# A change to a kernel

A Trainium2 kernel in Tile. Each change is traced through the code before it is run; then its result is given, and at the end why.

## The inputs

From the reference program:

~~~python
D_MODEL = 1024
BATCH = 1
SEQ = 512
DEPTH = 1
NSA_HEADS = 8
NSA_KV_HEADS = 2
NSA_HEAD_DIM = 64
NSA_GROUP = NSA_HEADS // NSA_KV_HEADS
NSA_WIDTH = NSA_HEADS * NSA_HEAD_DIM
CMP_BLOCK = 32
CMP_STRIDE = 16
SLC_BLOCK = 64
SLC_TOPK = 16
WINDOW = 512
Q_BLOCK = 128
FORCE_SCORE = 1e4
NEG_INF = -1e30
RWKV_HEADS = 8
RWKV_HEAD_DIM = 64
RWKV_WIDTH = RWKV_HEADS * RWKV_HEAD_DIM
DECAY_RANK = 64
ICLR_RANK = 64
VRES_RANK = 32
GATE_RANK = 128
LNX_EPS = 1e-5 * RWKV_HEAD_DIM
D_FF = 2816
CONV_WIDTH = 3
EPS = 1e-6
NSA_Q_COLS = NSA_WIDTH
NSA_KV_COLS = NSA_KV_HEADS * NSA_HEAD_DIM
NSA_GATE_COLS = NSA_HEADS * 3
RWKV_SPLITS = (RWKV_WIDTH, RWKV_WIDTH, RWKV_WIDTH, DECAY_RANK, ICLR_RANK, GATE_RANK)
RWKV_COLS = sum(RWKV_SPLITS)
MERGE_COLS = 2 * D_MODEL
IN_SPLITS = (NSA_Q_COLS, NSA_KV_COLS, NSA_KV_COLS, NSA_KV_COLS, NSA_KV_COLS, NSA_KV_COLS, NSA_KV_COLS, NSA_GATE_COLS, RWKV_COLS, MERGE_COLS)
IN_COLS = sum(IN_SPLITS)
N_ATT_GROUPS = 3
ATT_HEADS_PER_GROUP = 4
def setup_inputs(seed=0):
    out = dict(first_inputs(seed))
    for name, value in second_inputs(seed + 1).items():
        if name != "x":
            out[name + "_2"] = value
    return out
def setup_inputs(seed=0):
    import zlib
    import numpy as np
    out = dict(_drawn_inputs(seed))
    spreads = {}
    factors = {'qk_gain': 3.752,
     'rwkv_k_k': 14.975,
     'rwkv_ln_b': 3.709,
     'conv_b_2': 8.0,
     'mlstm_i_bias_2': 64.0,
     'ffn2_pre_g_2': 2.734,
     'ffn2_post_g_2': 3.935}
    for name, (base, spread) in spreads.items():
        noise = np.random.default_rng([zlib.crc32(name.encode()), seed]).standard_normal(out[name].shape)
        drawn = base * np.exp(spread * noise) if base else spread * noise
        out[name] = __import__('jax').numpy.asarray(drawn.astype(out[name].dtype))
    for name, factor in factors.items():
        out[name] = (out[name] * factor).astype(out[name].dtype)
    return out
~~~

## The kernel

This version passes the check below. Parts that the changes do not touch are left out, as marked.

~~~python
from contextlib import ExitStack
import numpy as np
import concourse.bass as bass
from concourse import mybir
F32 = mybir.dt.float32
F32R = mybir.dt.float32r
I32 = mybir.dt.int32
AF = mybir.ActivationFunctionType
ALU = mybir.AluOpType
AX = mybir.AxisListType
PSUM = bass.MemoryType.PSUM
DRAM = bass.MemoryType.DRAM
P = 128
T = 512
NT = 4
D = 1024
NK = 8
NEG = -1e30
NFF = 22
DECAY = float(np.float32(np.exp(np.float32(-0.5))))
W1_Q, W1_KC, W1_VC, W1_KS, W1_VS, W1_KW, W1_VW, W1_GL, W1_RW, W1_MG = (
    0, 512, 640, 768, 896, 1024, 1152, 1280, 1304, 3096)
W2_Q, W2_K, W2_V, W2_QK, W2_VM, W2_OM, W2_I, W2_F, W2_GA, W2_GM = (
    0, 1536, 3072, 4608, 6656, 7680, 8704, 8708, 8712, 9736)
def _rng(a, n=P):
    return np.arange(a, a + n)
def _weight_plan():
    plan = []
    def fm(name, cols, nk):
        for k in range(nk):
            plan.append((name, k, cols))
    def tm(name, c0, nk):
        for k in range(nk):
            plan.append((name, k, _rng(c0)))
            plan.append((name, k, _rng(c0 + P)))
# ... lines 36 to 38 left out
        for base in (4, 0, 8):
# ... lines 40 to 50 left out
    for m in range(NK):
        fm("w_out", _rng(m * P), NK)
    for m in range(NFF):
        fm("ffn_up", _rng(m * P), NK)
        fm("ffn_up", _rng(NFF * P + m * P), NK)
    for m in range(NK):
        fm("ffn_down", _rng(m * P), NFF)
    def swiglu(n):
        for m in range(NFF):
            fm(f"ffn{n}_w_gate_2", _rng(m * P), NK)
            fm(f"ffn{n}_w_up_2", _rng(m * P), NK)
        for m in range(NK):
            fm(f"ffn{n}_w_down_2", _rng(m * P), NFF)
    swiglu(1)
    for g in range(3):
        for base in (W2_Q, W2_K):
            for h in range(4):
                fm("w_in_2", _rng(base + (4 * g + h) * P), NK)
        for q in range(2):
            tm("w_in_2", W2_V + g * 512 + q * 256, NK)
    gates = -np.ones(P, int)
    gates[0:4] = _rng(W2_F, 4)
    gates[32:36] = _rng(W2_I, 4)
    fm("w_in_2", gates, NK)
# ... lines 75 to 78 left out
    for m in range(NK):
        fm("w_in_2", _rng(W2_OM + m * P), NK)
    for m in range(NK):
        fm("w_in_2", _rng(W2_GA + m * P), NK)
        fm("w_in_2", _rng(W2_GM + m * P), NK)
        fm("w_att_branch_2", _rng(m * P), 4)
        fm("w_mlstm_branch_2", _rng(m * P), NK)
    for m in range(NK):
        fm("w_out_2", _rng(m * P), NK)
    swiglu(2)
    return plan
_PLAN = _weight_plan()
NCH = (len(_PLAN) + 7) // 8
# ... lines 92 to 94 left out
    for s, (name, k, cols) in enumerate(_PLAN):
# ... lines 96 to 105 left out
def _vec_spec():
    names = [("norm_mix", 8), ("norm_ffn", 8), ("rwkv_mu", 14), ("rwkv_w0", 4), ("rwkv_a0", 4),
             ("rwkv_k_k", 4), ("rwkv_k_a", 4), ("rwkv_r_k", 4), ("qk_gain", 4), ("cmp_pe", 64),
             ("ffn_conv", 132), ("ffn1_pre_g_2", 8), ("ffn1_post_g_2", 8), ("mix_pre_g_2", 8),
             ("mix_post_g_2", 8), ("ffn2_pre_g_2", 8), ("ffn2_post_g_2", 8), ("conv_w_2", 64),
             ("conv_b_2", 16), ("mlstm_head_g_2", 8), ("if_bias", 1)]
    off, spec = 0, {}
    for n, c in names:
        spec[n] = (off, c)
        off += c
    return spec, off
_VEC, NVEC = _vec_spec()
def _pack_vecs(inp):
    out = np.zeros((P, NVEC), np.float32)
    def put(name, a):
        o, n = _VEC[name]
        out[:, o:o + n] = a.reshape(P, n)
    def col(a):
        return np.ascontiguousarray(a.reshape(-1, P).T)
# ... lines 125 to 141 left out
def _const_spec():
    names = [("ident", 128), ("pmask", 128), ("cmask", 128), ("g2mask", 128), ("rmask", 128),
             ("ones", 128), ("triu", 128), ("sel", 32), ("scan", 512), ("cadd", 128), ("cone", 128)]
    off, spec = 0, {}
    for n, c in names:
        spec[n] = (off, c)
        off += c
    return spec, off
_CST, NCST = _const_spec()
# ... lines 151 to 154 left out
    def put(name, a):
        o, n = _CST[name]
        out[:, o:o + n] = a
# ... lines 158 to 186 left out
    for g, dil in enumerate((1, 4, 16)):
# ... lines 188 to 215 left out
class Net:
    def __init__(self, tc, A, out, dbg=None, stop=None):
        self.tc, self.nc, self.A, self.out = tc, tc.nc, A, out
        self.dbg = dbg or {}
        self.stop = stop
        self.slot = 0
        self.cur = (-1, None, None)
        self.flip = 0
    def dump(self, name, ap):
        if name in self.dbg:
            d = self.dbg[name]
            if ap.dtype != F32:
                ap = ap.bitcast(F32)
            self.nc.sync.dma_start(d, ap)
    def vec(self, name, j=0, n=1):
        o, _ = _VEC[name]
        return self.vecs[:, o + j:o + j + n]
    def cst(self, name):
        o, n = _CST[name]
        return self.csts[:, o:o + n]
    def t(self, tag, bufs, shape=(P, T), dtype=F32):
        return self.ph.tile(list(shape), dtype, tag=tag, name=tag, bufs=bufs)
    def pool(self, name, space=None):
        kw = {} if space is None else {"space": space}
        return self.tc.tile_pool(name=name, bufs=1, reuse_waits="tile", **kw)
    def gx(self):
        return self.gp.tile([P, T], F32, tag="x", name="x", bufs=NK)
    def gsplit(self):
        return (self.gp.tile([P, T], F32R, tag="xh", name="xh", bufs=NK),
                self.gp.tile([P, T], F32R, tag="xl", name="xl", bufs=NK))
    def gt2(self, which, dtype=F32):
        return self.gp.tile([P, T], dtype, tag=which, name=which, bufs=NK)
    def tmp(self):
        return self.t(self.tmpt, self.ntmp)
    def stream(self, sm, tmp, ntmp):
        self.smt, self.tmpt, self.ntmp = sm, tmp, ntmp
    def small(self, n, tag, bufs=4):
        tag = f"{self.smt}_{tag}"
        return self.sp.tile([P, n], F32, tag=tag, name=tag, bufs=bufs)
    def ps(self, tag):
        tag = self.smt if tag == "sm" else tag
        return self.pp.tile([P, T], F32, tag=tag, name=tag, bufs=self.psb[tag])
    def next_slots(self, n=1):
        c, j = divmod(self.slot, 8)
        nc = self.nc
        if self.cur[0] != c:
            raw = self.wp.tile([P, 8 * P], F32, tag="wraw", name="wraw", bufs=2)
            nc.sync.dma_start(raw, self.A["wall"][c])
            hi = self.wp.tile([P, 8 * P], F32R, tag="whi", name="whi", bufs=2)
            lo = self.wp.tile([P, 8 * P], F32R, tag="wlo", name="wlo", bufs=2)
            nc.scalar.copy(hi, raw)
            nc.vector.tensor_tensor(lo, raw, hi.bitcast(F32), op=ALU.subtract)
            self.cur = (c, hi, lo)
        assert j + n <= 8
        self.slot += n
        _, hi, lo = self.cur
        return hi[:, j * P:(j + n) * P], lo[:, j * P:(j + n) * P]
    def linF(self, xs):
        nc = self.nc
        ps = self.ps("lin")
        n = len(xs)
        for k, (xh, xl) in enumerate(xs):
            wh, wl = self.next_slots()
            nc.tensor.matmul(ps, wh, xh, start=(k == 0), stop=False)
            nc.tensor.matmul(ps, wh, xl, start=False, stop=False)
            nc.tensor.matmul(ps, wl, xh, start=False, stop=(k == n - 1))
        return ps
    def linT(self, xs, sel, evac):
        nc = self.nc
        ws = [self.next_slots(2) for _ in xs]
        n = len(xs)
        for i in range(NT):
            ps = self.ps("lin")
            o = ps[:, 0:256]
            for k, (xh, xl) in enumerate(xs):
                wh, wl = ws[k]
                nc.tensor.matmul(o, sel(xh, i), wh, start=(k == 0), stop=False)
                nc.tensor.matmul(o, sel(xl, i), wh, start=False, stop=False)
                nc.tensor.matmul(o, sel(xh, i), wl, start=False, stop=(k == n - 1))
            evac(i, o)
    def evac(self, out, in_):
        self.flip ^= 1
        if self.flip:
            self.nc.scalar.copy(out, in_)
        else:
            self.nc.vector.tensor_copy(out, in_)
    def split(self, src, hi, lo):
        self.nc.scalar.copy(hi, src)
        self.nc.vector.tensor_tensor(lo, src, hi.bitcast(F32), op=ALU.subtract)
    def split_scaled(self, src, g, hi, lo):
        self.nc.scalar.activation(hi, src, AF.Copy, scale=g)
        self.nc.vector.scalar_tensor_tensor(lo, src, g, hi.bitcast(F32), op0=ALU.mult, op1=ALU.subtract)
    def rsqrt(self, a, tag="rsq"):
        nc = self.nc
        n = a.shape[-1]
        p = a.shape[0]
        y = self.small(n, tag + "y", 2)[:p]
        t = self.small(n, tag + "t", 2)[:p]
        nc.vector.tensor_scalar(y.bitcast(I32), a.bitcast(I32), -0.5, float(0x5F3759DF), op0=ALU.mult, op1=ALU.add)
        for k in range(3):
            nc.vector.tensor_tensor(t, y, y, op=ALU.mult)
            nc.vector.scalar_tensor_tensor(t, t, -0.5, a, op0=ALU.mult, op1=ALU.mult)
            nc.vector.scalar_tensor_tensor(a if k == 2 else y, t, 1.5, y, op0=ALU.add, op1=ALU.mult)
    def stat_add(self, acc, src, scale=1.0):
        nc = self.nc
        sq = self.tmp()
        nc.scalar.activation(sq, src, AF.Square, scale=scale)
        if acc is None:
            return sq
        nc.vector.tensor_tensor(sq, sq, acc, op=ALU.add)
        return sq
    def stat_cols(self, acc, mul, add, orders=(1,)):
        nc = self.nc
        no = len(orders)
        ps = self.ps("sm")
        pv = ps[:, 0:NT * 32].rearrange("p (i e) -> p i e", i=NT)
        cols = self.small(4 * no, "statc", 2)
        for oi, dil in enumerate(orders):
            for i in range(NT):
                a = acc[:, i * P:(i + 1) * P] if dil == 1 else acc[:, i::dil]
                nc.tensor.matmul(pv[:, i, :], a, self.cst("ones")[:, 0:32], start=True, stop=True)
            nc.vector.tensor_scalar(cols[:, 4 * oi:4 * oi + 4], pv[:, :, 0], mul, add, op0=ALU.mult, op1=ALU.add)
        self.rsqrt(cols)
        return cols
    def bcast_rows(self, cols, out):
        nc = self.nc
        ps = self.ps("sm")
        for i in range(NT):
            nc.tensor.transpose(ps[:, i * P:(i + 1) * P], cols[:, i:i + 1].to_broadcast([P, P]), self.cst("ident"))
        nc.scalar.copy(out, ps)
    def head_rstd(self, src, mul, add, op_max=None):
        nc = self.nc
        sq = self.tmp()
        nc.scalar.activation(sq, src, AF.Square)
        ps = self.ps("sm")
        pv = ps[:, 0:NT * 32].rearrange("p (i e) -> p i e", i=NT)
        for i in range(NT):
            nc.tensor.matmul(pv[:, i, :], sq[:, i * P:(i + 1) * P], self.cst("sel"), start=True, stop=True)
        c = self.small(8, "hrc", 3)
        cv = c.rearrange("p (i e) -> p i e", i=NT)
        if op_max is None:
            nc.vector.tensor_scalar(cv, pv[:, :, 0:2], mul, add, op0=ALU.mult, op1=ALU.add)
        else:
            nc.vector.tensor_scalar(cv, pv[:, :, 0:2], op_max, None, op0=ALU.max)
        self.rsqrt(c)
        ex = sq
        nc.vector.tensor_copy(ex.rearrange("p (i e f) -> p (i e) f", i=NT, e=2),
                              c.unsqueeze(2).to_broadcast([P, 8, 64]))
        ps2 = self.ps("sm")
        for i in range(NT):
            nc.tensor.transpose(ps2[:, i * P:(i + 1) * P], ex[:, i * P:(i + 1) * P], self.cst("ident"))
        return ps2
    def transposeF2T(self, src, out):
        ps = self.ps("sm")
        for i in range(NT):
            self.nc.tensor.transpose(ps[:, i * P:(i + 1) * P], src[:, i * P:(i + 1) * P], self.cst("ident"))
        self.evac(out, ps)
    def run(self):
        tc, nc = self.tc, self.nc
        with ExitStack() as es:
            gp = es.enter_context(tc.tile_pool(name="glob", bufs=1))
            self.sp = es.enter_context(tc.tile_pool(name="small", bufs=4))
            self.wp = es.enter_context(tc.tile_pool(name="wts", bufs=2))
            self.dr = es.enter_context(tc.tile_pool(name="dscr", bufs=1, space=DRAM))
            self.csts = gp.tile([P, NCST], F32, name="csts")
            self.vecs = gp.tile([P, NVEC], F32, name="vecs")
            self.gp = gp
            self.x = [self.gx() for _ in range(NK)]
            self.R = gp.tile([P, T], F32, name="R")
            nc.sync.dma_start(self.vecs, self.A["vecs"])
            for k in range(NK):
                (nc.scalar if k % 2 else nc.gpsimd).dma_start(self.x[k], self.A["xT"][k])
            nc.scalar.dma_start(self.csts, self.A["cst"])
            self.dv = gp.tile([P, 54], F32, name="dv")
            dv = self.dv
            nc.vector.tensor_scalar(dv[:, 0:8], self.vec("rwkv_w0", 0, 8), 0.5, None, op0=ALU.mult)
            nc.vector.tensor_scalar(dv[:, 8:12], self.vec("rwkv_k_a", 0, 4), -1.0, 1.0, op0=ALU.mult, op1=ALU.add)
            nc.vector.tensor_scalar(dv[:, 12:15], self.vec("qk_gain", 1, 3), self.vec("qk_gain", 0), None, op0=ALU.mult)
            nc.vector.tensor_scalar(dv[:, 16:24], self.vec("mlstm_head_g_2", 0, 8), 0.5, None, op0=ALU.mult)
            nc.vector.tensor_scalar(dv[:, 24:32], self.vec("mix_post_g_2", 0, 8), 0.5, None, op0=ALU.mult)
            nc.vector.tensor_scalar(dv[:, 40:54], self.vec("rwkv_mu", 0, 14), -1.0, 1.0, op0=ALU.mult, op1=ALU.add)
            ident = self.cst("ident")
            self.id2 = gp.tile([P, 64], F32, name="id2")
            nc.vector.tensor_tensor(self.id2, ident[:, 0:64], ident[:, 64:128], op=ALU.add)
            self.dM = [self.dr.tile([2, NT, P, 64], F32, name=f"dM{h}") for h in range(2)]
# ... lines 401 to 405 left out
            with self.pool("f1") as self.ph, self.pool("f1p", PSUM) as self.pp:
# ... lines 407 to 413 left out
                if self.stop == "f1":
                    return self.finish()
                acc = self.x_norm("ffn1_pre_g_2")
                self.rms_rows(acc)
                self.swiglu(acc, 1)
                if self.stop == "f2":
                    return self.finish()
                acc = self.x_norm("mix_pre_g_2")
            with self.pool("m2") as self.pm, self.pool("m2p", PSUM) as self.pp:
                self.psb = {"lin": 3, "sm": 3, "acc": 2}
                self.mixer2(acc)
                if self.stop == "m2":
                    return self.finish()
                acc = self.acc
            with self.pool("f3") as self.ph, self.pool("f3p", PSUM) as self.pp:
                self.psb = {"lin": 6, "sm": 2}
                self.stream("sm", "tmp", 6)
                self.rms_rows(acc)
                self.swiglu(acc, 2)
                self.finish()
    def x_norm(self, g):
        acc, self.xs = None, []
        for k in range(NK):
            h, l = self.gsplit()
            self.split_scaled(self.x[k], self.vec(g, k), h, l)
            self.xs.append((h, l))
            acc = self.stat_add(acc, self.x[k])
        return acc
    def rms_rows(self, acc, orders=(1,)):
        cols = self.stat_cols(acc, 1.0 / D, 1e-6, orders)
        self.R = self.gp.tile([P, T], F32, tag="R", name="R", bufs=1)
        self.bcast_rows(cols, self.R)
        return cols
    def conv_ffn(self):
        nc = self.nc
        acts = []
        for m in range(NFF):
            cs = []
            for s in range(2):
                ps = self.linF(self.xs)
                u = self.t("u", 3, (P, T + 8))
                nc.gpsimd.memset(u[:, 0:2], 0.0)
                nc.vector.tensor_tensor(u[:, 2:T + 2], ps, self.R, op=ALU.mult)
                w = lambda j: self.vec("ffn_conv", (s * NFF + m) * 3 + j)
                c = self.tmp()
                nc.scalar.activation(c, u[:, 2:T + 2], AF.Copy, scale=w(2))
                nc.vector.scalar_tensor_tensor(c, u[:, 1:T + 1], w(1), c, op0=ALU.mult, op1=ALU.add)
                nc.vector.scalar_tensor_tensor(c, u[:, 0:T], w(0), c, op0=ALU.mult, op1=ALU.add)
                cs.append(c)
            nc.scalar.activation(cs[0], cs[0], AF.Silu)
            acts.append(self.product_split(cs[0], cs[1]))
        return acts
    def product_split(self, a, b):
        nc = self.nc
        nc.vector.tensor_tensor(a, a, b, op=ALU.mult)
        hi, lo = self.t("ah", NFF, (P, T), F32R), self.t("al", NFF, (P, T), F32R)
        self.split(a, hi, lo)
        return hi, lo
    def swiglu(self, acc, n):
        nc = self.nc
        acts = []
        for m in range(NFF):
            a, b = self.tmp(), self.tmp()
            ps = self.linF(self.xs)
            nc.vector.tensor_tensor(a, ps, self.R, op=ALU.mult)
            nc.scalar.activation(a, a, AF.Silu)
            ps = self.linF(self.xs)
            nc.vector.tensor_tensor(b, ps, self.R, op=ALU.mult)
            acts.append(self.product_split(a, b))
        self.post_norm(acts, f"ffn{n}_post_g_2", self.vec(f"ffn{n}_post_g_2", 0, NK), 1.0, 0.5)
    def post_norm(self, acts, name, g, fs, rs):
        nc = self.nc
        acc, fg = None, []
        for m in range(NK):
            ps = self.linF(acts)
            f = self.gp.tile([P, T], F32, tag="xh", name="fg", bufs=NK)
            nc.scalar.activation(f, ps, AF.Copy, scale=g[:, m:m + 1])
            fg.append(f)
            acc = self.stat_add(acc, ps, fs)
        cols = self.stat_cols(acc, 1.0 / (D * rs * rs), 1e-6 / (rs * rs))
        self.R = self.gp.tile([P, T], F32, tag="R", name="R", bufs=1)
        self.bcast_rows(cols, self.R)
        for m in range(NK):
            nc.vector.tensor_tensor(fg[m], fg[m], self.R, op=ALU.mult)
            nc.vector.tensor_tensor(self.x[m], self.x[m], fg[m], op=ALU.add)
    def finish(self):
        for k in range(NK):
            self.nc.sync.dma_start(self.out[k], self.x[k])
    def mixer1(self):
        nc = self.nc
        self.orw = self.pm.tile([P, 4, T], F32, name="orw")
# ... lines 505 to 533 left out
            def front(p):
                self.stream("rw", "tmp", 5)
                st[p] = self.rwkv_in(p)
            def inv(p):
                self.stream("rc", "tmp", 5)
                self.rwkv_inv(p, st[p])
            def chain(p):
                self.stream("rc", "tmp", 5)
                self.rwkv_chain(p, st[p])
# ... lines 543 to 553 left out
        with self.pool("m1m") as self.pq, self.pool("m1np", PSUM) as self.pp:
            self.psb = {"lin": 2, "rw": 3, "np": 2, "no": 1}
            self.th = [self.pq.tile([P, T], F32, name=f"th{m}") for m in range(2 * NK)]
# ... lines 557 to 563 left out
            with self.pool("m1y") as self.ph:
                self.stream("rw", "tmp", 4)
                self.merge1()
    def shifted(self, m, tag, bufs):
        nc = self.nc
        ps = self.linF(self.xs)
        self.zps.reverse()
        zp = self.zps[0]
        nc.vector.tensor_tensor(zp[:, 1:T + 1], ps, self.R, op=ALU.mult)
        z = self.t(tag, bufs)
        nc.scalar.activation(z, zp[:, 1:T + 1], AF.Copy, scale=self.dv[:, 40 + m:41 + m])
        nc.vector.scalar_tensor_tensor(z, zp[:, 0:T], self.vec("rwkv_mu", m), z, op0=ALU.mult, op1=ALU.add)
        return z
    def rwkv_in(self, p):
        nc = self.nc
        dv = self.dv
        tmp = self.tmp
# ... lines 581 to 585 left out
        ps = self.ps("sm")
        nc.tensor.matmul(ps, self.lora[0][0:64, cs], self.zwa[0:64], start=True, stop=True)
        lw = tmp()
        nc.scalar.activation(lw, ps, AF.Tanh, bias=dv[:, p:p + 1], scale=0.5)
        nc.scalar.activation(lw, lw, AF.Copy, scale=-0.5 * DECAY, bias=-0.5 * DECAY)
# ... lines 591 to 593 left out
        G = tmp()
# ... lines 595 to 597 left out
        nc.scalar.activation(Gi, cum, AF.Exp, scale=-1.0)
        nc.vector.tensor_copy(gc, G[:, 63::64])
        nc.vector.tensor_tensor(ar[:, 1, :], zr, G, op=ALU.mult)
        ps = self.ps("sm")
        nc.tensor.matmul(ps, self.lora[0][64:128, cs], self.zwa[64:128], start=True, stop=True)
        a = tmp()
        nc.scalar.activation(a, ps, AF.Tanh, bias=dv[:, 4 + p:5 + p], scale=0.5)
        nc.scalar.activation(a, a, AF.Copy, scale=0.5, bias=0.5)
        kk = tmp()
        nc.scalar.activation(kk, zk, AF.Copy, scale=self.vec("rwkv_k_k", p))
# ... lines 608 to 616 left out
        nc.vector.tensor_tensor(kt, a, Gi, op=ALU.mult)
        def amat(src, u, tag):
            ps = self.ps("sm")
            pv = ps.rearrange("p (i e) -> p i e", i=NT)
            rows = slice(64 * u, 64 * u + 64)
            for i in range(NT):
                for c in range(2):
                    t0 = i * P + c * 64
                    nc.tensor.matmul(pv[64 * c:64 * c + 64, i, :], src[rows, t0:t0 + 64],
                                     ar[rows, :, t0:t0 + 64], start=True, stop=True)
            d = self.t(tag, 4, (P, NT, P))
            nc.vector.tensor_tensor(d, pv, self.cst("rmask").unsqueeze(1).to_broadcast([P, NT, P]), op=ALU.mult)
            return d
        AB = [amat(b, u, "AB") for u in range(2)]
        FT = self.t("FT", 2, (P, 32, 32))
        dA = self.dr.tile([2, NT, P, 64], F32, tag="dA", name="dA", bufs=2)
# ... lines 633 to 638 left out
        AK = [amat(kt, u, "AK") for u in range(2)]
        rk = tmp()
        nc.vector.scalar_tensor_tensor(rk, zr, self.vec("rwkv_r_k", p), a, op0=ALU.mult, op1=ALU.mult)
        ps = self.ps("sm")
        pv = ps[:, 0:NT * 32].rearrange("p (i e) -> p i e", i=NT)
# ... lines 644 to 648 left out
        for src, dec in ((zv, False), (ar[:, 0, :], False), (b, True), (kt, True)):
# ... lines 650 to 658 left out
    def diag(self, d, b):
        v = d.rearrange("h i (c r) x -> (h i c) r x", c=2)
        return v[:, 32 * b:32 * b + 32, 32 * b:32 * b + 32]
    def rwkv_inv(self, p, s):
        nc = self.nc
        FT, AB = s["FT"], s["AB"]
        MT = self.t("MT", 1, (P, 8, 32))
# ... lines 666 to 687 left out
        ps = self.ps("sm")
        pv = ps[:, 0:256].rearrange("p (h e) -> p h e", h=8)
# ... lines 690 to 695 left out
        ps = self.ps("sm")
        pv = ps[:, 0:256].rearrange("p (h e) -> p h e", h=8)
# ... lines 698 to 707 left out
    def rwkv_chain(self, p, s):
# ... lines 709 to 717 left out
        H = self.h0
        y = self.t("y", 1, (P, 8, 64))
        chunk = [slice(64 * c, 64 * c + 64) for c in range(2)]
        for ip in range(2):
# ... lines 722 to 735 left out
            UW = self.t("UW", 2, (P, 2, 4, 64))
            self.evac(UW, pv)
            TE = []
# ... lines 739 to 763 left out
            for n in range(4):
# ... lines 765 to 769 left out
                H = self.t("H", 5, (P, 64))
# ... lines 771 to 784 left out
        nc.vector.tensor_tensor(y, y, st.unsqueeze(2).to_broadcast([P, 8, 64]), op=ALU.subtract)
# ... lines 786 to 791 left out
        nc.vector.tensor_tensor(y, y, sv.unsqueeze(2).to_broadcast([P, 8, 64]), op=ALU.mult)
# ... lines 793 to 799 left out
        ps = self.ps("h")
# ... lines 801 to 804 left out
        ps = self.ps("h")
        lg = self.t("lg", 1, (P, P))
        nc.sync.dma_start(lg, self.A["lora"][1][:, p * P:(p + 1) * P])
        nc.tensor.matmul(ps, lg, self.sg, start=True, stop=True)
        nc.vector.tensor_tensor(yF, ps, yF, op=ALU.mult)
        self.dump(f"orw{p}", yF)
    def nsa_proj(self):
        nc = self.nc
        dv = self.dv
        tmp = self.tmp
        pt = lambda n, tag: self.pm.tile([P, T], F32, tag=tag, name=tag, bufs=n)
# ... lines 816 to 844 left out
        ps = self.linF(self.xs)
        gf = tmp()
        nc.vector.tensor_tensor(gf[0:32], ps[0:32], self.R[0:32], op=ALU.mult)
        ps = self.ps("sm")
        pv = ps[:, 0:NT * 32].rearrange("p (i e) -> p i e", i=NT)
        for i in range(NT):
            nc.tensor.transpose(pv[:, i, :], gf[0:32, i * P:(i + 1) * P], self.cst("ident")[0:32, 0:32])
        gt = self.pm.tile([P, NT, 32], F32, name="gt")
        nc.scalar.activation(gt, pv, AF.Tanh, scale=0.5)
        nc.vector.tensor_scalar(gt, gt, 0.5, 0.5, op0=ALU.mult, op1=ALU.add)
        self.nsa_in = qn, kn, vn, zc, gt
    def nsa(self):
        nc = self.nc
        dv = self.dv
        ident = self.cst("ident")
        tmp = self.tmp
        qn, kn, vn, zc, gt = self.nsa_in
        gv = gt[:, :, 0:24].rearrange("p i (h b) -> p i h b", b=3)
        self.onsF = [self.pq.tile([P, T], F32, name=f"onsF{k}") for k in range(4)]
        cmp_out = []
        for b in range(2):
            z = zc[b]
            zA = self.t("zA", 1)
            zB = self.t("zB", 1)
            pe = self.vec("cmp_pe", 32 * b, 32)
            nc.gpsimd.memset(zB[:, T - 16:T], 0.0)
            nc.vector.tensor_tensor(zA.rearrange("p (n l) -> p n l", l=16), z.rearrange("p (n l) -> p n l", l=16),
# ... lines 872 to 875 left out
            hp = self.ps("no")
# ... lines 877 to 924 left out
        for i in range(NT):
# ... lines 926 to 928 left out
            for p in range(4):
                nc.tensor.matmul(ps[:, p * 64:p * 64 + 64], qn[p][:, tk], kbd.rearrange("p a b -> p (a b)"),
                                 start=True, stop=True)
            sc = self.t("csc", 2, (P, 8, 32))
            cadd = self.cst("cadd")[:, 32 * i:32 * i + 32].unsqueeze(1).to_broadcast([P, 8, 32])
            cone = self.cst("cone")[:, 32 * i:32 * i + 32].unsqueeze(1).to_broadcast([P, 8, 32])
            nc.vector.tensor_tensor(sc, ps[:, 0:256].rearrange("p (h n) -> p h n", n=32), cadd, op=ALU.add)
            mx = self.small(8, "cmx")
            nc.vector.tensor_reduce(mx, sc, axis=AX.X, op=ALU.max)
            nc.vector.tensor_tensor(sc, sc, mx.unsqueeze(2).to_broadcast([P, 8, 32]), op=ALU.subtract)
            nc.scalar.activation(sc, sc, AF.Exp)
            lc = self.small(8, "clc")
# ... lines 941 to 954 left out
            po = self.ps("no")
# ... lines 956 to 964 left out
                po = self.ps("no")
# ... lines 966 to 998 left out
    def merge1(self):
# ... lines 1000 to 1013 left out
        ys = []
        for m in range(NK):
# ... lines 1016 to 1021 left out
            self.split(th[0], hi, lo)
            ys.append((hi, lo))
        for m in range(NK):
            ps = self.linF(ys)
            nc.vector.scalar_tensor_tensor(self.x[m], ps, 0.5, self.x[m], op0=ALU.mult, op1=ALU.add)
        self.acc = self.x_norm("norm_ffn")
    def mixer2(self, acc):
        nc = self.nc
        self.att = self.pm.tile([P, 4, T], F32, name="att")
        self.ml = self.pm.tile([P, NK, T], F32, name="mlo")
        self.stream("sm", "tmp", 4)
        with self.pool("m2a") as self.ph:
            self.rc = self.rms_rows(acc, (1, 4))
            self.attention2()
        with self.pool("m2b") as self.ph:
            self.mlstm()
        with self.pool("m2c") as self.ph:
            self.merge2()
    def attention2(self):
        nc = self.nc
        ident = self.cst("ident")
        o, _ = _CST["pmask"]
# ... lines 1044 to 1046 left out
        scale = float(128.0 ** -0.5)
        probs, stats, vals = [], [], []
        for g, dil in enumerate((1, 4, 16)):
            n = T // dil
            rope = [self.t("rope", 4) for _ in range(2)]
            for z in range(2):
                nc.gpsimd.dma_start(rope[z][0:32], self.A["rope"][g, z])
            qk = []
            for w in range(2):
                for h in range(4):
                    ps = self.linF(self.xs)
                    q = self.t("qk", 9)
                    qv = q.rearrange("p (c n) -> p n c", c=dil)
                    psv = ps.rearrange("p (n c) -> p n c", c=dil)
                    rv = self.R.rearrange("p (n c) -> p n c", c=dil)
                    nc.vector.scalar_tensor_tensor(qv, psv, scale if w == 0 else 1.0, rv, op0=ALU.mult, op1=ALU.mult)
                    sw = self.t("rt", 4)
                    nc.sync.dma_start(sw[0:16], q[16:32])
                    nc.sync.dma_start(sw[16:32], q[0:16])
                    nc.gpsimd.tensor_tensor(sw[0:32], sw[0:32], rope[1][0:32], op=ALU.mult)
                    u = self.t("rt", 4)
                    nc.vector.tensor_tensor(u[0:32], q[0:32], rope[0][0:32], op=ALU.mult)
# ... lines 1069 to 1072 left out
            for z in range(2):
# ... lines 1074 to 1076 left out
                else:
                    sel = lambda a, i: a[:, i * P:(i + 1) * P]
                    rc = self.rc[:, 0:4]
                def evac(i, ps, z=z, rc=rc):
                    nc.scalar.activation(v[:, i, z * 256:(z + 1) * 256], ps, AF.Copy, scale=rc[:, i:i + 1])
                self.linT(self.xs, sel, evac)
            if dil == 16:
                dv = self.dr.tile([T, T], F32, name="dv16")
# ... lines 1085 to 1129 left out
        ex = self.dr.tile([T, 2, 8], F32, name="dex")
# ... lines 1131 to 1151 left out
        nc.vector.tensor_tensor(cf, cf, mn.unsqueeze(1).to_broadcast([P, 3, NT, 4]), op=ALU.mult)
        ey = self.dr.tile([2, T, 4], F32, name="dey")
# ... lines 1154 to 1162 left out
            po = self.ps("acc")
# ... lines 1164 to 1205 left out
        ps = self.linF(self.xs)
# ... lines 1207 to 1209 left out
        ps = self.ps("sm")
        pv = ps[:, 0:NT * 36].rearrange("p (i e) -> p i e", i=NT)
# ... lines 1212 to 1233 left out
        for src in (lfv, ic):
# ... lines 1235 to 1242 left out
        ps = self.ps("sm")
# ... lines 1244 to 1249 left out
        nc.scalar.activation(em, mc, AF.Exp, scale=-1.0)
        ps = self.ps("sm")
# ... lines 1252 to 1254 left out
        ps = self.ps("sm")
        nc.tensor.matmul(ps[:, 0:32], self.cst("ones"), lf, start=True, stop=True)
        ft = self.t("ftot", 1, (P, NT, 4))
        nc.vector.tensor_copy(ft, ps[:, 0:16].rearrange("p (i h) -> p i h", i=NT))
        rs = self.t("rs", 1, (P, NT, 4))
        nc.vector.tensor_tensor(rs, ic, fl, op=ALU.subtract)
# ... lines 1261 to 1266 left out
        qk = []
# ... lines 1268 to 1283 left out
            def evac(i, ps, z=z):
                nc.scalar.activation(vm[i][:, z, :], ps, AF.Copy, scale=self.rc[:, i:i + 1])
# ... lines 1286 to 1317 left out
                po = self.ps("acc")
# ... lines 1319 to 1350 left out
    def merge2(self):
        nc = self.nc
        sp = []
        for src, n in ((self.att, 4), (self.ml, NK)):
# ... lines 1355 to 1360 left out
        ys = []
        for m in range(NK):
# ... lines 1363 to 1373 left out
            hi, lo = self.t("yh", 8, (P, T), F32R), self.t("yl", 8, (P, T), F32R)
            self.split(th[0], hi, lo)
            ys.append((hi, lo))
        self.post_norm(ys, "mix", self.dv[:, 24:32], 0.5, 1.0)
        self.acc = self.x_norm("ffn2_pre_g_2")
def kernel(**inputs):
    import concourse.bacc as bacc
    import concourse.tile as tile
    from concourse.bass_utils import run_bass_kernel_spmd
    arrays = _pack(inputs)
    nc = bacc.Bacc("TRN2", target_bir_lowering=False, num_devices=1)
    aps = {n: nc.dram_tensor(n, a.shape, F32, kind="ExternalInput").ap() for n, a in arrays.items()}
    out = nc.dram_tensor("out", (NK, P, T), F32, kind="ExternalOutput").ap()
    with tile.TileContext(nc) as tc:
        Net(tc, aps, out).run()
    r = run_bass_kernel_spmd(nc, [arrays], core_ids=[0])
    return np.ascontiguousarray(r.results[0]["out"].reshape(D, T).T)[None]
~~~

## The check

Each version is built for the chip and then run in the instruction-level simulator with its race detector on. The run must end, and the outputs must be finite and agree with the reference within bounds. A version can fail by a data race, a semaphore race, a deadlock, NaN or inf, wrong values, a read of memory that it has not written, or a refusal by the build. The simulator fills memory that was never written with NaN and refuses most reads of bytes that still belong to an earlier tile. Tile gives a tile its slot at its first write; tiles of one tag take their slots in the order in which the code first writes them, while other ready work may be reordered; a deadlock over slots is found when the kernel is built. The race detector takes semaphore waits and drains, with what follows from them, as order. Queue order serves between TensorE's matmuls and transposes, except in the row-tile case below; on another engine it does not order a compute instruction's write after an earlier compute instruction's read, whatever the distance. It also counts as data races, when nothing orders them, two engines on one PSUM bank and 32-partition quadrant, reads included; two matmuls from different row tiles of one tiling mode into one bank and quadrant; and two Pool instructions in which different Q7 cores both read or both write the same 16 partitions, the cores being counted from each operand's start partition. A wait on an engine's compute instruction covers its earlier compute instructions. Most reads of SBUF or PSUM bytes last written under another tensor's name are refused, padding included.

## Change 1, to the kernel above

~~~diff
--- before.py
+++ after.py
@@ -17,6 +17,7 @@
 NK = 8
 NEG = -1e30
 NFF = 22
+HALF = (slice(0, 256), slice(256, 512))
 DECAY = float(np.float32(np.exp(np.float32(-0.5))))
 W1_Q, W1_KC, W1_VC, W1_KS, W1_VS, W1_KW, W1_VW, W1_GL, W1_RW, W1_MG = (
     0, 512, 640, 768, 896, 1024, 1152, 1280, 1304, 3096)
@@ -55,15 +56,17 @@
         fm("ffn_up", _rng(NFF * P + m * P), NK)
     for m in range(NK):
         fm("ffn_down", _rng(m * P), NFF)
+    def last(name, nk, nl):
+        for m in list(range(NK)) + list(range(NK - nl, NK)):
+            fm(name, _rng(m * P), nk)
     def swiglu(n):
-        for m in range(NFF):
+        for m in [0, 1] + list(range(NFF)):
             fm(f"ffn{n}_w_gate_2", _rng(m * P), NK)
             fm(f"ffn{n}_w_up_2", _rng(m * P), NK)
-        for m in range(NK):
-            fm(f"ffn{n}_w_down_2", _rng(m * P), NFF)
+        last(f"ffn{n}_w_down_2", NFF, 2)
     swiglu(1)
     for g in range(3):
-        for base in (W2_Q, W2_K):
+        for base in [W2_Q] * (2 if g == 0 else 1) + [W2_K]:
             for h in range(4):
                 fm("w_in_2", _rng(base + (4 * g + h) * P), NK)
         for q in range(2):
@@ -83,8 +86,7 @@
         fm("w_in_2", _rng(W2_GM + m * P), NK)
         fm("w_att_branch_2", _rng(m * P), 4)
         fm("w_mlstm_branch_2", _rng(m * P), NK)
-    for m in range(NK):
-        fm("w_out_2", _rng(m * P), NK)
+    last("w_out_2", NK, 4)
     swiglu(2)
     return plan
 _PLAN = _weight_plan()
@@ -270,15 +272,15 @@
         self.slot += n
         _, hi, lo = self.cur
         return hi[:, j * P:(j + n) * P], lo[:, j * P:(j + n) * P]
-    def linF(self, xs):
-        nc = self.nc
-        ps = self.ps("lin")
+    def linF(self, xs, tk=slice(0, T)):
+        nc = self.nc
+        ps = self.ps("lin")[:, 0:tk.stop - tk.start]
         n = len(xs)
         for k, (xh, xl) in enumerate(xs):
             wh, wl = self.next_slots()
-            nc.tensor.matmul(ps, wh, xh, start=(k == 0), stop=False)
-            nc.tensor.matmul(ps, wh, xl, start=False, stop=False)
-            nc.tensor.matmul(ps, wl, xh, start=False, stop=(k == n - 1))
+            nc.tensor.matmul(ps, wh, xh[:, tk], start=(k == 0), stop=False)
+            nc.tensor.matmul(ps, wh, xl[:, tk], start=False, stop=False)
+            nc.tensor.matmul(ps, wl, xh[:, tk], start=False, stop=(k == n - 1))
         return ps
     def linT(self, xs, sel, evac):
         nc = self.nc
@@ -316,33 +318,34 @@
             nc.vector.tensor_tensor(t, y, y, op=ALU.mult)
             nc.vector.scalar_tensor_tensor(t, t, -0.5, a, op0=ALU.mult, op1=ALU.mult)
             nc.vector.scalar_tensor_tensor(a if k == 2 else y, t, 1.5, y, op0=ALU.add, op1=ALU.mult)
-    def stat_add(self, acc, src, scale=1.0):
-        nc = self.nc
-        sq = self.tmp()
+    def stat_add(self, acc, src, scale=1.0, out=None):
+        nc = self.nc
+        sq = self.tmp()[:, 0:src.shape[-1]]
         nc.scalar.activation(sq, src, AF.Square, scale=scale)
         if acc is None:
             return sq
-        nc.vector.tensor_tensor(sq, sq, acc, op=ALU.add)
-        return sq
-    def stat_cols(self, acc, mul, add, orders=(1,)):
-        nc = self.nc
-        no = len(orders)
+        out = sq if out is None else out
+        nc.vector.tensor_tensor(out, sq, acc, op=ALU.add)
+        return out
+    def stat_cols(self, acc, mul, add, dil=1):
+        nc = self.nc
+        n = acc.shape[-1] // P
         ps = self.ps("sm")
-        pv = ps[:, 0:NT * 32].rearrange("p (i e) -> p i e", i=NT)
-        cols = self.small(4 * no, "statc", 2)
-        for oi, dil in enumerate(orders):
-            for i in range(NT):
-                a = acc[:, i * P:(i + 1) * P] if dil == 1 else acc[:, i::dil]
-                nc.tensor.matmul(pv[:, i, :], a, self.cst("ones")[:, 0:32], start=True, stop=True)
-            nc.vector.tensor_scalar(cols[:, 4 * oi:4 * oi + 4], pv[:, :, 0], mul, add, op0=ALU.mult, op1=ALU.add)
+        pv = ps[:, 0:n * 32].rearrange("p (i e) -> p i e", i=n)
+        cols = self.small(4, "statc", 4)[:, 0:n]
+        for i in range(n):
+            a = acc[:, i * P:(i + 1) * P] if dil == 1 else acc[:, i::dil]
+            nc.tensor.matmul(pv[:, i, :], a, self.cst("ones")[:, 0:32], start=True, stop=True)
+        nc.vector.tensor_scalar(cols, pv[:, :, 0], mul, add, op0=ALU.mult, op1=ALU.add)
         self.rsqrt(cols)
         return cols
     def bcast_rows(self, cols, out):
         nc = self.nc
+        n = cols.shape[-1]
         ps = self.ps("sm")
-        for i in range(NT):
+        for i in range(n):
             nc.tensor.transpose(ps[:, i * P:(i + 1) * P], cols[:, i:i + 1].to_broadcast([P, P]), self.cst("ident"))
-        nc.scalar.copy(out, ps)
+        nc.scalar.copy(out, ps[:, 0:n * P])
     def head_rstd(self, src, mul, add, op_max=None):
         nc = self.nc
         sq = self.tmp()
@@ -377,15 +380,16 @@
             self.sp = es.enter_context(tc.tile_pool(name="small", bufs=4))
             self.wp = es.enter_context(tc.tile_pool(name="wts", bufs=2))
             self.dr = es.enter_context(tc.tile_pool(name="dscr", bufs=1, space=DRAM))
-            self.csts = gp.tile([P, NCST], F32, name="csts")
+            self.csts = gp.tile([P, NCST - 256], F32, name="csts")
             self.vecs = gp.tile([P, NVEC], F32, name="vecs")
             self.gp = gp
             self.x = [self.gx() for _ in range(NK)]
-            self.R = gp.tile([P, T], F32, name="R")
+            self.R = gp.tile([P, T], F32, tag="R", name="R", bufs=1)
+            self.rc = gp.tile([P, 8], F32, name="rc")
             nc.sync.dma_start(self.vecs, self.A["vecs"])
             for k in range(NK):
                 (nc.scalar if k % 2 else nc.gpsimd).dma_start(self.x[k], self.A["xT"][k])
-            nc.scalar.dma_start(self.csts, self.A["cst"])
+            nc.scalar.dma_start(self.csts, self.A["cst"][:, 0:NCST - 256])
             self.dv = gp.tile([P, 54], F32, name="dv")
             dv = self.dv
             nc.vector.tensor_scalar(dv[:, 0:8], self.vec("rwkv_w0", 0, 8), 0.5, None, op0=ALU.mult)
@@ -415,22 +419,18 @@
                     return self.finish()
                 acc = self.x_norm("ffn1_pre_g_2")
                 self.rms_rows(acc)
-                self.swiglu(acc, 1)
+                self.swiglu(1, "mix_pre_g_2")
                 if self.stop == "f2":
                     return self.finish()
-                acc = self.x_norm("mix_pre_g_2")
             with self.pool("m2") as self.pm, self.pool("m2p", PSUM) as self.pp:
                 self.psb = {"lin": 3, "sm": 3, "acc": 2}
-                self.mixer2(acc)
+                self.mixer2()
                 if self.stop == "m2":
                     return self.finish()
-                acc = self.acc
             with self.pool("f3") as self.ph, self.pool("f3p", PSUM) as self.pp:
                 self.psb = {"lin": 6, "sm": 2}
                 self.stream("sm", "tmp", 6)
-                self.rms_rows(acc)
-                self.swiglu(acc, 2)
-                self.finish()
+                self.swiglu(2, None)
     def x_norm(self, g):
         acc, self.xs = None, []
         for k in range(NK):
@@ -439,11 +439,10 @@
             self.xs.append((h, l))
             acc = self.stat_add(acc, self.x[k])
         return acc
-    def rms_rows(self, acc, orders=(1,)):
-        cols = self.stat_cols(acc, 1.0 / D, 1e-6, orders)
+    def rms_rows(self, acc):
+        cols = self.stat_cols(acc, 1.0 / D, 1e-6)
         self.R = self.gp.tile([P, T], F32, tag="R", name="R", bufs=1)
         self.bcast_rows(cols, self.R)
-        return cols
     def conv_ffn(self):
         nc = self.nc
         acts = []
@@ -451,7 +450,7 @@
             cs = []
             for s in range(2):
                 ps = self.linF(self.xs)
-                u = self.t("u", 3, (P, T + 8))
+                u = self.t("u", 2, (P, T + 8))
                 nc.gpsimd.memset(u[:, 0:2], 0.0)
                 nc.vector.tensor_tensor(u[:, 2:T + 2], ps, self.R, op=ALU.mult)
                 w = lambda j: self.vec("ffn_conv", (s * NFF + m) * 3 + j)
@@ -469,10 +468,18 @@
         hi, lo = self.t("ah", NFF, (P, T), F32R), self.t("al", NFF, (P, T), F32R)
         self.split(a, hi, lo)
         return hi, lo
-    def swiglu(self, acc, n):
-        nc = self.nc
-        acts = []
-        for m in range(NFF):
+    def swiglu(self, n, following):
+        nc = self.nc
+        ab = [(self.tmp(), self.tmp()) for _ in range(2)]
+        for tk in HALF:
+            for a, b in ab:
+                ps = self.linF(self.xs, tk)
+                nc.vector.tensor_tensor(a[:, tk], ps, self.R[:, tk], op=ALU.mult)
+                nc.scalar.activation(a[:, tk], a[:, tk], AF.Silu)
+                ps = self.linF(self.xs, tk)
+                nc.vector.tensor_tensor(b[:, tk], ps, self.R[:, tk], op=ALU.mult)
+        acts = [self.product_split(a, b) for a, b in ab]
+        for m in range(2, NFF):
             a, b = self.tmp(), self.tmp()
             ps = self.linF(self.xs)
             nc.vector.tensor_tensor(a, ps, self.R, op=ALU.mult)
@@ -480,22 +487,47 @@
             ps = self.linF(self.xs)
             nc.vector.tensor_tensor(b, ps, self.R, op=ALU.mult)
             acts.append(self.product_split(a, b))
-        self.post_norm(acts, f"ffn{n}_post_g_2", self.vec(f"ffn{n}_post_g_2", 0, NK), 1.0, 0.5)
-    def post_norm(self, acts, name, g, fs, rs):
-        nc = self.nc
-        acc, fg = None, []
-        for m in range(NK):
+        fg = [self.t("fg", NK) for _ in range(NK)]
+        self.post_norm(acts, fg, self.vec(f"ffn{n}_post_g_2", 0, NK), 1.0, 0.5, 2, following)
+    def post_norm(self, acts, fg, g, fs, rs, nl, following):
+        nc = self.nc
+        acc = None
+        for m in range(NK - nl):
             ps = self.linF(acts)
-            f = self.gp.tile([P, T], F32, tag="xh", name="fg", bufs=NK)
-            nc.scalar.activation(f, ps, AF.Copy, scale=g[:, m:m + 1])
-            fg.append(f)
+            nc.scalar.activation(fg[m], ps, AF.Copy, scale=g[:, m:m + 1])
             acc = self.stat_add(acc, ps, fs)
-        cols = self.stat_cols(acc, 1.0 / (D * rs * rs), 1e-6 / (rs * rs))
-        self.R = self.gp.tile([P, T], F32, tag="R", name="R", bufs=1)
-        self.bcast_rows(cols, self.R)
-        for m in range(NK):
-            nc.vector.tensor_tensor(fg[m], fg[m], self.R, op=ALU.mult)
-            nc.vector.tensor_tensor(self.x[m], self.x[m], fg[m], op=ALU.add)
+        self.xs = [] if following is None else [self.gsplit() for _ in range(NK)]
+        for h, tk in enumerate(HALF):
+            a = acc[:, tk]
+            for m in range(NK - nl, NK):
+                ps = self.linF(acts, tk)
+                nc.scalar.activation(fg[m][:, tk], ps, AF.Copy, scale=g[:, m:m + 1])
+                a = self.stat_add(a, ps, fs)
+            cols = self.stat_cols(a, 1.0 / (D * rs * rs), 1e-6 / (rs * rs))
+            R = self.tmp()[:, 0:256]
+            self.bcast_rows(cols, R)
+            for k in range(NK):
+                eng = nc.vector if k % 2 else nc.gpsimd
+                eng.tensor_tensor(fg[k][:, tk], fg[k][:, tk], R, op=ALU.mult)
+                nc.vector.tensor_tensor(self.x[k][:, tk], self.x[k][:, tk], fg[k][:, tk], op=ALU.add)
+                if following is None:
+                    nc.sync.dma_start(self.out[k][:, tk], self.x[k][:, tk])
+                else:
+                    xh, xl = self.xs[k]
+                    self.split_scaled(self.x[k][:, tk], self.vec(following, k), xh[:, tk], xl[:, tk])
+            if following is None:
+                continue
+            if h == 0:
+                self.R = self.gp.tile([P, T], F32, tag="R", name="R", bufs=1)
+                self.accn = self.t("accn", 1)
+            a = None
+            for k in range(NK):
+                a = self.stat_add(a, self.x[k][:, tk], out=self.accn[:, tk] if k == NK - 1 else None)
+            cols = self.stat_cols(a, 1.0 / D, 1e-6)
+            nc.vector.tensor_copy(self.rc[:, 2 * h:2 * h + 2], cols)
+            self.bcast_rows(cols, self.R[:, tk])
+        if following == "mix_pre_g_2":
+            nc.vector.tensor_copy(self.rc[:, 4:8], self.stat_cols(self.accn, 1.0 / D, 1e-6, 4))
     def finish(self):
         for k in range(NK):
             self.nc.sync.dma_start(self.out[k], self.x[k])
@@ -861,6 +893,8 @@
         qn, kn, vn, zc, gt = self.nsa_in
         gv = gt[:, :, 0:24].rearrange("p i (h b) -> p i h b", b=3)
         self.onsF = [self.pq.tile([P, T], F32, name=f"onsF{k}") for k in range(4)]
+        ccst = self.t("ccst", 1, (P, 2, NT, 32))
+        nc.sync.dma_start(ccst.rearrange("p z i n -> p (z i n)"), self.A["cst"][:, NCST - 256:])
         cmp_out = []
         for b in range(2):
             z = zc[b]
@@ -930,8 +964,8 @@
                 nc.tensor.matmul(ps[:, p * 64:p * 64 + 64], qn[p][:, tk], kbd.rearrange("p a b -> p (a b)"),
                                  start=True, stop=True)
             sc = self.t("csc", 2, (P, 8, 32))
-            cadd = self.cst("cadd")[:, 32 * i:32 * i + 32].unsqueeze(1).to_broadcast([P, 8, 32])
-            cone = self.cst("cone")[:, 32 * i:32 * i + 32].unsqueeze(1).to_broadcast([P, 8, 32])
+            cadd = ccst[:, 0, i:i + 1, :].to_broadcast([P, 8, 32])
+            cone = ccst[:, 1, i:i + 1, :].to_broadcast([P, 8, 32])
             nc.vector.tensor_tensor(sc, ps[:, 0:256].rearrange("p (h n) -> p h n", n=32), cadd, op=ALU.add)
             mx = self.small(8, "cmx")
             nc.vector.tensor_reduce(mx, sc, axis=AX.X, op=ALU.max)
@@ -1025,13 +1059,12 @@
             ps = self.linF(ys)
             nc.vector.scalar_tensor_tensor(self.x[m], ps, 0.5, self.x[m], op0=ALU.mult, op1=ALU.add)
         self.acc = self.x_norm("norm_ffn")
-    def mixer2(self, acc):
+    def mixer2(self):
         nc = self.nc
         self.att = self.pm.tile([P, 4, T], F32, name="att")
         self.ml = self.pm.tile([P, NK, T], F32, name="mlo")
         self.stream("sm", "tmp", 4)
         with self.pool("m2a") as self.ph:
-            self.rc = self.rms_rows(acc, (1, 4))
             self.attention2()
         with self.pool("m2b") as self.ph:
             self.mlstm()
@@ -1052,14 +1085,24 @@
             for z in range(2):
                 nc.gpsimd.dma_start(rope[z][0:32], self.A["rope"][g, z])
             qk = []
+            if g == 0:
+                q0 = [self.t("qk", 9) for _ in range(4)]
+                for tk in HALF:
+                    for q in q0:
+                        ps = self.linF(self.xs, tk)
+                        nc.vector.scalar_tensor_tensor(q[:, tk], ps, scale, self.R[:, tk], op0=ALU.mult, op1=ALU.mult)
             for w in range(2):
                 for h in range(4):
-                    ps = self.linF(self.xs)
-                    q = self.t("qk", 9)
-                    qv = q.rearrange("p (c n) -> p n c", c=dil)
-                    psv = ps.rearrange("p (n c) -> p n c", c=dil)
-                    rv = self.R.rearrange("p (n c) -> p n c", c=dil)
-                    nc.vector.scalar_tensor_tensor(qv, psv, scale if w == 0 else 1.0, rv, op0=ALU.mult, op1=ALU.mult)
+                    if g == 0 and w == 0:
+                        q = q0[h]
+                    else:
+                        ps = self.linF(self.xs)
+                        q = self.t("qk", 9)
+                        qv = q.rearrange("p (c n) -> p n c", c=dil)
+                        psv = ps.rearrange("p (n c) -> p n c", c=dil)
+                        rv = self.R.rearrange("p (n c) -> p n c", c=dil)
+                        nc.vector.scalar_tensor_tensor(qv, psv, scale if w == 0 else 1.0, rv, op0=ALU.mult,
+                                                       op1=ALU.mult)
                     sw = self.t("rt", 4)
                     nc.sync.dma_start(sw[0:16], q[16:32])
                     nc.sync.dma_start(sw[16:32], q[0:16])
@@ -1374,8 +1417,8 @@
             hi, lo = self.t("yh", 8, (P, T), F32R), self.t("yl", 8, (P, T), F32R)
             self.split(th[0], hi, lo)
             ys.append((hi, lo))
-        self.post_norm(ys, "mix", self.dv[:, 24:32], 0.5, 1.0)
-        self.acc = self.x_norm("ffn2_pre_g_2")
+        fg = [self.ml[:, k, :] for k in range(NK)]
+        self.post_norm(ys, fg, self.dv[:, 24:32], 0.5, 1.0, 4, "ffn2_pre_g_2")
 def kernel(**inputs):
     import concourse.bacc as bacc
     import concourse.tile as tile
~~~

### Trace

**Step 1. Hunks.**
- `HALF`: column slices 0:256 and 256:512.
- `_weight_plan`: `last` repeats the final `nl` output tiles. `swiglu` repeats m = 0, 1. W2_Q of g = 0 is listed twice. `w_out_2` repeats four tiles.
- `linF`: takes `tk`, and the PSUM view shrinks to the slice width.
- `stat_add`, `stat_cols`, `bcast_rows`: width taken from the operand. `statc` goes to 4 bufs.
- `run`: `csts` is 256 columns shorter, `rc` is a glob tile, and `R` has a tag. `finish` is folded into `post_norm` for f3.
- `conv_ffn`: `u` goes from 3 to 2 bufs.
- `swiglu`/`post_norm`: halves, new tags `fg` and `accn`, Pool multiplies, and the next norm built in.
- `nsa`: `ccst`, [P,2,4,32], loaded by DMA.
- `mixer2`, `attention2`: rc comes from glob, and the first four q tiles are made in halves.
- `merge2`: `fg` becomes slices of `self.ml`.

**Step 2. Does the plan order match the consumption order?** `swiglu` consumes (m0, m1) for the first half, (m0, m1) for the second, then 2..21. The plan `[0, 1] + list(range(NFF))` gives 0,1,0,1,2..21. `post_norm` with nl = 2 consumes 0..5, then 6,7, then 6,7, and `last` gives 0..7,6,7. With nl = 4 it is 0..3, 4..7, 4..7, also equal. Attention g = 0 consumes Q0..3, Q0..3, K0..3, matching `[W2_Q] * 2 + [W2_K]`. The order is right.

**Step 3. How many slots does each added piece take?** Weights are fetched eight to a chunk: `c, j = divmod(self.slot, 8)`.
- swiglu gate/up: 24·2·8 = 384, against 352 before. Both are 0 mod 8.
- down: 10·22 = 220, against 8·22 = 176. 176 is 0 mod 8; 220 = 27·8 + 4 is 4 mod 8.
- extra Q: 32, 0 mod 8.
- `w_out_2`: 12·8 = 96, 0 mod 8.

The slot counter at the start of `attention2` is therefore shifted by 4 modulo 8 from the passing code. No printed line rounds it up; `next_slots` only does `self.slot += n`.

**Step 4. Does the parity assert fire?** `assert j + n <= 8` with n = 2: an even j stays at most 6, so 6 + 2 = 8 holds. An offset of 4 does not trip it.

**Step 5. Does the offset matter to chunk lifetimes?** `linF` uses each weight immediately, so a chunk ends while the next arrives. `linT` is different: `ws = [self.next_slots(2) for _ in xs]` takes 16 slots for eight xs before any matmul. All four i then read `ws[k]` for every k.
- Starting at j = 0: chunks c and c+1, two tiles each of `whi` and `wlo`, which have `bufs=2`. This fits.
- Starting at j = 4: k = 0,1 in chunk c; k = 2..5 in c+1; k = 6,7 in c+2. Three chunks are live under two bufs.

**Step 6. Which offset does the passing code have there?** The part of the plan for the first block is partly left out, so its total cannot be formed directly. From `swiglu(1)` up to the first `linT`, the old plan adds only multiples of 8: 352, 176, and 64 for eight q/k tiles. The offset at `linT` was that at the start of `swiglu(1)`. If it had been anything but 0, the old code would already hold three chunks. Whether that is impossible decides the question, so the schedule is run next.

**Step 7. Can three chunks pass through two slots?** In `attention2`, g = 0, z = 0, chunk c is already loaded by the last k tile; call its tile W0, with W1 and W2 for the next two.
- W2's first write (`nc.scalar.copy(hi, raw)`) needs a slot, so W0 must be released.
- W0's last readers are the matmuls of i = 3, k = 0,1.
- i = 3 writes a fourth `lin` tile, and `self.psb = {"lin": 3, "sm": 3, "acc": 2}` gives three. It needs the i = 0 bank released.
- That bank is released after `evac(0, o)`, which reads the accumulation after k = 7.
- k = 7 of i = 0 reads W2.

So W2 waits for W0, W0 for i = 3, i = 3 for the i = 0 evacuation, and that for W2. Reordering ready matmuls cannot break this cycle, since every link is a data or slot dependency. The old code passes, so its offset at `linT` was 0; the new one is 4.

**Step 8. Could an unseen line realign?** Lines left out before `swiglu(1)` are unchanged by the diff, and the shift of 4 arises after them, inside `post_norm`. Between it and the first `linT`, every `next_slots` caller is printed except around lines 1044 to 1046 and 1069 to 1072, also unchanged. A change of slot there would have to match entries of the printed plan.

**Step 9. Space in f1.** Known bytes per partition: x 16384, xh/xl 32768, R 2048, csts 5632, vecs 1548, weights 24576, ah/al 90112, fg 16384, accn 2048, u 4160, tmp at six bufs 12288. That makes 207948 against about 212992. The tmp count, the small pool and other glob tiles are partly unseen. The total cannot be formed, and it remains a second risk at build.

**Step 10. New operands.** The Pool multiply `eng.tensor_tensor(fg[k][:, tk], ..., R)` touches SBUF only; the Trainium skill's PSUM page bars GpSimd from PSUM, and nothing here is there. Input and output of each Q7 core are its own partitions. `R` is written by `nc.scalar.copy(out, ps[:, 0:n * P])`, n = 2, 256 columns, exactly its view.

**Step 11. rc, accn, csts.** `rc[:, 0:2]` and `[:, 2:4]` are written for h = 0, 1, and `[:, 4:8]` by the dil = 4 statistics, before `attention2`. `accn` gets both halves through `out=` at k = 7 before `acc[:, i::dil]` reads it. `cadd` and `cone` are the last 256 constants; `ccst` loads those under its own name. These close.

**Step 12. tmp in `merge2`, 4 bufs.** `acc` stays live through both halves, leaving three slots for a running sum, a new square and `R`. That suffices.

**Step 13. Weighing.** The slot cycle in `linT` follows on every schedule from 220 mod 8 = 4. It should be met as a build-time deadlock over `whi`/`wlo` slots. The space total in f1 comes second and is unproven. The forecast is a deadlock.

Verdict before the run: it deadlocks (chance of passing: 5 in 100).

### Result

The version deadlocked.

~~~text
DeadlockException: Deadlock detected!
Tile whi_12090 (needed by I-12092, InstTensorCopy from kernel.py::268) is waiting for a slot of tag 'whi' (without tag= or offset=, a tile's tag is its name) of pool 'wts' (bufs=2); all of that tag's slots are held by whi_12056, whi_12084.
Tile wraw_12204 (needed by I-12205, InstDMACopy from kernel.py::265) is waiting for a slot of tag 'wraw' (without tag= or offset=, a tile's tag is its name) of pool 'wts' (bufs=2); all of that tag's slots are held by wraw_12088, wraw_12198.
Tile lin_12172 (needed by I-12173, InstMatmult from kernel.py::294) is waiting for a slot of tag 'lin' (without tag= or offset=, a tile's tag is its name) of pool 'm2p' (bufs=3); all of that tag's slots are held by lin_12094, lin_12120, lin_12146.
Tile acc_13753 (needed by I-13754, InstMatmult from kernel.py::1207) is waiting for a slot of tag 'acc' (without tag= or offset=, a tile's tag is its name) of pool 'm2p' (bufs=2); all of that tag's slots are held by acc_13651, acc_13702.
If the tiles on a line above must be live at the same time, raise bufs= for their tag or give some of them another tag.
  line 1430, in kernel: with tile.TileContext(nc) as tc:
~~~

## Trying a fix

Steps 5 to 7 found this: whi_12090 waits while whi_12056 and whi_12084 hold both slots, and lin_12172 waits behind lin_12094, lin_12120 and lin_12146. Step 3's 220 slots set it off. Four padding slots realign every `linT`; `bufs=3` would need scarce SBUF.

~~~diff
--- before.py
+++ after.py
@@ -65,4 +65,5 @@
             fm(f"ffn{n}_w_up_2", _rng(m * P), NK)
         last(f"ffn{n}_w_down_2", NFF, 2)
+        fm(f"ffn{n}_w_down_2", _rng(0), 4)
     swiglu(1)
     for g in range(3):
@@ -490,4 +491,5 @@
         fg = [self.t("fg", NK) for _ in range(NK)]
         self.post_norm(acts, fg, self.vec(f"ffn{n}_post_g_2", 0, NK), 1.0, 0.5, 2, following)
+        self.next_slots(4)
     def post_norm(self, acts, fg, g, fs, rs, nl, following):
         nc = self.nc
~~~

The down part becomes 220 + 4 = 224 slots, 0 modulo 8, in plan and consumption alike, so each `linT` again spans two chunks. At offset 4, `next_slots(4)` meets its assertion and loads no chunk. No tile is added. The padding entries are ordinary weight tiles. The space in f1 and hidden lines that read the shortened `csts` remain risks; a pass is likely. Chance of passing: 85 in 100.

The patched version passed the check.

The run confirms that aligning the counter after the down weights clears the deadlock, in the check alone; the patched version was not run on a chip. The patch cures the fault and gives up only four unused plan entries per `swiglu`. No `linT` follows `swiglu(2)`, so no run showed its padding to be needed. `bufs=3` was not tried, and whether f1 has room for it rests partly on left-out lines.

## Why change 1 failed

The rule, from the message and the stated Tile rules: a tile holds its slot until its last use, read or write, is done, so the build deadlocks when every holder of a slot can finish its uses only after the tile that waits for the slot, be it through data or through other slots. `ws = [self.next_slots(2) for _ in xs]` gathers 16 weight tiles, two chunks from j = 0 and three from j = 4. With three, the first chunk is still to be read by i = 3, which waits for a `lin` bank, and the first bank is freed only after the third chunk is read. The passing kernel has the same `linT`; a start at j = 0 protected it.

On a chip. The build stops while the instructions are being ordered, so no program exists and nothing reaches a chip.

The trace in hindsight. The forecast was right, by the true cause. Steps 3, 5 and 7 decided it, and the passing run of the patched version bears them out.

Step 9 is false in "csts 5632": NCST is 1696, less 256 leaves 1440 columns, 5760 bytes, so the listed sum is 208076, not 207948. Its six tmp buffers in f1 rest on a left-out line. The space doubt it kept open is settled: the patched version keeps those tiles and builds.

Step 6 did not see the first block's total; step 7 inferred offset 0 from the old kernel passing, which is sound. Step 12 rests partly on left-out lines of `merge2`.

To carry over. When a change alters how many tiles a packed weight stream holds, take the new count modulo the chunk size and recount the chunks live at once in each later consumer that collects many slots before use, against `bufs`. Where they exceed it, follow what the release of the oldest chunk waits for, slots of other tags included: here the three `lin` banks close the cycle.
